# A change to a kernel

A Trainium2 kernel in Tile. Each change is traced through the code before it is run; then its result is given, and at the end why.

## The inputs

From the reference program:

~~~python
D_MODEL = 1024
BATCH = 1
SEQ = 1024
DEPTH = 1
EPS = 1e-6
NEG_INF = -1e30
Q_BLOCK = 128
MLA_HEADS = 8
MLA_NOPE = 64
MLA_ROPE = 32
MLA_V = 64
MLA_Q_RANK = 384
MLA_KV_RANK = 256
ROPE_THETA = 10000.0
NSA_HEADS = 8
NSA_KV_HEADS = 2
NSA_REP = NSA_HEADS // NSA_KV_HEADS
NSA_DH = 64
L_CMP = 32
D_CMP = 16
CMP_HID = 128
L_SEL = 64
N_SEL = 16
W_WIN = 512
D_MIX = MLA_HEADS * MLA_V + NSA_HEADS * NSA_DH
NSA_KV = NSA_KV_HEADS * NSA_DH
D_IN = MLA_Q_RANK + MLA_KV_RANK + MLA_ROPE + NSA_HEADS * NSA_DH + 6 * NSA_KV + 3 * NSA_HEADS
D_FF = 2816
CONV_W = 3
kernel_name = 'mla_nsa_hybrid_convffn'
_drawn_inputs = setup_inputs
def setup_inputs(seed: int = 0) -> dict:
    key = jax.random.key(seed)
    ks = jax.random.split(key, 20)
    f32 = jnp.float32
    L = DEPTH
    def nrm(k, shape, fan_in):
        return jax.random.normal(k, shape, f32) * (fan_in ** -0.5)
    def gain(k, shape):
        return 1.0 + 0.01 * jax.random.normal(k, shape, f32)
    return {
        'x': jax.random.normal(ks[0], (BATCH, SEQ, D_MODEL), f32),
        'attn_norm': gain(ks[1], (L, D_MODEL)),
        'w_in': nrm(ks[2], (L, D_MODEL, D_IN), D_MODEL),
        'q_norm': gain(ks[3], (L, MLA_Q_RANK)),
        'kv_norm': gain(ks[4], (L, MLA_KV_RANK)),
        'w_uq': nrm(ks[5], (L, MLA_Q_RANK, MLA_HEADS * (MLA_NOPE + MLA_ROPE)), MLA_Q_RANK),
        'w_ukv': nrm(ks[6], (L, MLA_KV_RANK, MLA_HEADS * (MLA_NOPE + MLA_V)), MLA_KV_RANK),
        'cmp_pos_k': 0.1 * jax.random.normal(ks[7], (L, L_CMP, NSA_DH), f32),
        'cmp_pos_v': 0.1 * jax.random.normal(ks[8], (L, L_CMP, NSA_DH), f32),
        'cmp_k_w1': nrm(ks[9], (L, L_CMP, NSA_DH, CMP_HID), L_CMP * NSA_DH),
        'cmp_k_w2': nrm(ks[10], (L, CMP_HID, NSA_DH), CMP_HID),
        'cmp_v_w1': nrm(ks[11], (L, L_CMP, NSA_DH, CMP_HID), L_CMP * NSA_DH),
        'cmp_v_w2': nrm(ks[12], (L, CMP_HID, NSA_DH), CMP_HID),
        'w_o': nrm(ks[13], (L, D_MIX, D_MODEL), D_MIX),
        'ffn_norm': gain(ks[14], (L, D_MODEL)),
        'w_up': nrm(ks[15], (L, D_MODEL, 2 * D_FF), D_MODEL),
        'conv_w': nrm(ks[16], (L, CONV_W, 2 * D_FF), CONV_W),
        'conv_b': 0.01 * jax.random.normal(ks[17], (L, 2 * D_FF), f32),
        'w_down': nrm(ks[18], (L, D_FF, D_MODEL), D_FF),
        'final_norm': gain(ks[19], (D_MODEL,)),
    }
def setup_inputs(seed=0):
    import zlib
    import numpy as np
    out = dict(_drawn_inputs(seed))
    spreads = {}
    factors = {'attn_norm': 8.0,
     'q_norm': 8.0,
     'kv_norm': 8.0,
     'cmp_pos_k': 8.0,
     'ffn_norm': 32.247,
     'conv_b': 32.195,
     'final_norm': 32.258,
     'cmp_pos_v': 8.0}
    for name, (base, spread) in spreads.items():
        noise = np.random.default_rng([zlib.crc32(name.encode()), seed]).standard_normal(out[name].shape)
        drawn = base * np.exp(spread * noise) if base else spread * noise
        out[name] = jnp.asarray(drawn.astype(out[name].dtype))
    for name, factor in factors.items():
        out[name] = (out[name] * factor).astype(out[name].dtype)
    return out
~~~

## The kernel

This version passes the check below. Parts that the changes do not touch are left out, as marked.

~~~python
from contextlib import ExitStack
import numpy as np
import concourse.bass as bass
import concourse.tile as tile
from concourse import mybir
from concourse._compat import with_exitstack
F32 = mybir.dt.float32
F32R = mybir.dt.float32r
AF = mybir.ActivationFunctionType
OP = mybir.AluOpType
AX = mybir.AxisListType.X
PSUM = bass.MemoryType.PSUM
DRAM = bass.MemoryType.DRAM
P = 128
T = 1024
DM = 1024
NQ = T // P
KD = DM // P
RANK_Q, RANK_KV = 384, 256
NF = 2816 // P
EPS = 1e-6
BIG = 1e30
TOP = 3e38
NCMP = 63
MLA_SCALE = 96 ** -0.5
SLOPES = [2.0 ** -(h + 1) for h in range(8)]
C_AN, C_QN, C_KVN, C_FN, C_ON = 0, 8, 11, 13, 21
C_CW, C_CB = 29, 29 + 3 * 2 * NF
C_PK = C_CB + 2 * NF
C_PV = C_PK + 32
C_QS = C_PV + 32
C_SL = C_QS + 4
NPRM = C_SL + 8
NS = 37
NW = 3
NT = 4
NH = 10
WARM = 8
FIRST = 1
RC, RR = (6, 0), (6, 2)
@with_exitstack
def body(ctx: ExitStack, tc: tile.TileContext, io, out):
    nc = tc.nc
    sb = ctx.enter_context(tc.tile_pool(name="sb", bufs=1))
    ps = ctx.enter_context(tc.tile_pool(name="ps", bufs=1, space=PSUM))
    dr = ctx.enter_context(tc.tile_pool(name="dr", bufs=1, space=DRAM))
    uid = [0]
    def nm(s):
        uid[0] += 1
        return f"{s}{uid[0]}"
    def big(shape, dt=F32, name="s"):
        return sb.tile(shape, dt, name=nm(name), tag="s", bufs=NS)
    def half(shape, dt=F32, name="h"):
        return sb.tile(shape, dt, name=nm(name), tag="h", bufs=NH)
    def const(shape, dt=F32, name="c"):
        return sb.tile(shape, dt, name=name, bufs=1)
    def wide(shape, dt=F32, name="wt"):
        return sb.tile(shape, dt, name=nm(name), tag="wt", bufs=NT)
    def small(shape, tag, bufs, dt=F32):
        return sb.tile(shape, dt, name=nm(tag), tag=tag, bufs=bufs)
    def psA():
        return ps.tile([P, 2, 512], F32, name=nm("A"), tag="A", bufs=2)
    def psB():
        return ps.tile([P, 512], F32, name=nm("B"), tag="B", bufs=3)
    mm = nc.tensor.matmul
    act = nc.scalar.activation
    dve = nc.vector
    pool = nc.gpsimd
    load = nc.sync.dma_start
    move = nc.sync.dma_start
    side = nc.gpsimd.dma_start
    def f(t):
        return t.bitcast(F32)
    def sub(e, o, a, b):
        if e == "dve":
            dve.tensor_tensor(out=o, in0=a, in1=f(b), op=OP.subtract)
        else:
            pool.tensor_tensor(out=o, in0=a, in1=f(b), op=OP.subtract)
    def split(x, he="act", le="pool", new=big):
        hi, lo = new(list(x.shape), F32R, "hi"), new(list(x.shape), F32R, "lo")
        if he == "act":
            act(hi, x, AF.Copy)
        else:
            dve.tensor_copy(hi, x)
        sub(le, lo, x, hi)
        return hi, lo
    def split_g(x, g):
        hi, lo = big(list(x.shape), F32R, "hi"), big(list(x.shape), F32R, "lo")
        act(hi, x, AF.Copy, scale=g)
        dve.scalar_tensor_tensor(lo, x, g, f(hi), op0=OP.mult, op1=OP.subtract)
        return hi, lo
    prm = const([P, NPRM], name="prm")
    nc.scalar.dma_start(prm[:, :C_CW], io["prm"][:, :C_CW])
    ident = const([P, P], name="ident")
    sel = small([8, 4, P], "sel", 1)
    ones = const([P, P], name="ones")
    dve.memset(ones, 1.0)
    def col(c, n=1):
        return prm[:, c:c + n]
    def load_w(ap, shape):
        w = sb.tile(shape, F32, name=nm("w"), tag="w", bufs=NW)
        with tc.issue_after(turn[load]):
            load(w, ap)
        return w
    def halves(t):
        return [t[:, 0:512], t[:, 512:1024]]
    clock, pend = [0], []
    def later(n, fn):
        pend.append((clock[0] + n, fn))
    def tick():
        clock[0] += 1
        run_now = [x for x in pend if x[0] <= clock[0]]
        pend[:] = [x for x in pend if x[0] > clock[0]]
        for _, fn in run_now:
            fn()
    def flush():
        while pend:
            tick()
    turn = {}
    def sumsq(acc, x, first, e=None):
        if first:
            act(acc, x, AF.Square)
            return
        s = big(list(x.shape), name="sq")
        act(s, x, AF.Square)
        (e or pool).tensor_tensor(out=acc, in0=s, in1=acc, op=OP.add)
    def rms_cols(accs, n):
        cs = []
        count = accs[0].shape[-1] // P
        for c in range(0, count, 4):
            w = min(4, count - c)
            b = psB()
            for k in range(w):
                for i, acc in enumerate(accs):
                    step = mm(b[:, k:k + 1], acc[:, (c + k) * P:(c + k + 1) * P], ones[:, 0:1],
                              start=i == 0, stop=i == len(accs) - 1)
                    turn["rms"] = step.ins
            v, t = [small([P, 4], n_, 2)[:, :w] for n_ in ("rmv", "rmt")]
            r = small([P, 4], "rmr", 10)[:, :w]
            dve.tensor_scalar(v, b[:, :w], 1.0 / n, EPS, op0=OP.mult, op1=OP.add)
            act(t, v, AF.Sqrt)
            dve.reciprocal(r, t)
            dve.scalar_tensor_tensor(t, r, -0.5, r, op0=OP.mult, op1=OP.mult)
            dve.tensor_tensor(out=t, in0=t, in1=v, op=OP.mult)
            dve.scalar_tensor_tensor(r, t, 1.5, r, op0=OP.add, op1=OP.mult)
            cs += [r[:, k:k + 1] for k in range(w)]
        return cs
    def rms_rows(rs, cs):
        for c in range(0, len(cs), 4):
            w = min(4, len(cs) - c)
            b = psB()
            for k in range(w):
                step = mm(b[:, k * P:(k + 1) * P], cs[c + k].to_broadcast([P, P]), ident, start=True, stop=True)
                turn["rms"] = step.ins
            if rs is None:
                return b[:, :w * P]
            dve.tensor_copy(rs[:, c * P:(c + w) * P], b[:, :w * P])
    def mm3(outs, wh, wl, hs, ls, start, stop):
        n = len(outs)
        for c in range(n):
            mm(outs[c], wh, hs[c], start=start, stop=False)
            mm(outs[c], wh, ls[c], start=False, stop=False)
        for c in range(n):
            mm(outs[c], wl, hs[c], start=False, stop=stop)
    def evac_scaled(outs, scale, rs, name="z"):
        t = big([P, T], name=name)
        for c in range(2):
            dve.scalar_tensor_tensor(t[:, c * 512:(c + 1) * 512], outs[c], scale, rs[:, c * 512:(c + 1) * 512],
                                     op0=OP.mult, op1=OP.mult)
        return t
    def distance(shape, pattern, base, name, new):
        d = new(shape, name=name)
        pool.iota(d, pattern=pattern, base=base, channel_multiplier=1, allow_small_or_imprecise_dtypes=True)
        return d
    def mask_into(d, op, lim):
        m = big(list(d.shape), name="m")
        pool.tensor_scalar(m, d, lim, BIG, op0=op, op1=OP.mult)
        pool.tensor_tensor(out=d, in0=d, in1=m, op=OP.add)
    M_KC, M_VC, M_KS, M_KW, M_QN, M_CQ, M_CKV = 0, 1, 2, 3, 4, 8, 11
# ... lines 180 to 182 left out
    first_w = [{} for _ in range(3)]
    warm = psB()
    act(sq[:, 0:1], ones[:, 0:1], AF.Copy)
    for _ in range(WARM):
        mm(warm[:, :P], ones, ones, start=True, stop=True)
    def in_turn(dma, dst, src):
        if dma in turn:
            with tc.issue_after(turn[dma]):
                turn[dma] = dma(dst, src).ins
        else:
            turn[dma] = dma(dst, src).ins
    def first_weights(m, k0, n, new, new_parts, e, dma):
        t, w = new([P, n, P], name="w0"), new_parts([P, 2, n, P], F32R, "w0p")
        in_turn(dma, t, io["w_in"][m][:, k0:k0 + n])
        def parts():
            act(w[:, 0], t, AF.Copy)
            sub(e, w[:, 1], t, w[:, 0])
        for k in range(n):
            first_w[m][k0 + k] = w[:, 0, k], w[:, 1, k]
        return parts
    def x_tile(k, s):
        n = s.stop - s.start
        x = big([P, n], name="x")
        in_turn(load, x, io["xT"][k * P:(k + 1) * P, s])
        def parts():
            h, l = split_g(x, col(C_AN + k))
            for c in range(0, n, 512):
                xh[k].append(h[:, c:c + 512])
                xl[k].append(l[:, c:c + 512])
        def squares():
            sumsq(sq[:, s], x, k == 0, dve if k > 2 else pool)
        return parts, squares
# ... lines 215 to 242 left out
    for m in range(3):
        if m < 2:
            a = psA()
            groups.append([a[:, 0], a[:, 1]])
        else:
            groups.append([psB(), psB()])
    first_z = []
    for k in range(KD):
        for m in range(3):
            with ExitStack() as stack:
                if "rms" in turn:
                    stack.enter_context(tc.issue_after(turn.pop("rms")))
                mm3(groups[m], *first_w[m][k], xh[k], xl[k], k == 0, k == KD - 1)
            if k == KD - 1:
# ... lines 257 to 262 left out
    ksw_d = dr.tile([2, P, T], F32, name="kswd")
    qn_d = dr.tile([P, 4, T], F32, name="qnd")
    move(ksw_d[0], ks_t)
    class Dense:
        def __init__(self, ap, done, mw=P):
            self.ap, self.done, self.mw = ap, done, mw
        def prep(self):
            self.w = split(load_w(self.ap, [P, KD, self.mw]), new=wide)
        def run(self):
            wh, wl = self.w
            a = psA()
            o = [a[:self.mw, 0], a[:self.mw, 1]]
            for k in range(KD):
                mm3(o, wh[:, k], wl[:, k], xh[k], xl[k], k == 0, k == KD - 1)
                tick()
            self.done(o)
    def run_items(items, ahead=2):
        for j in range(min(ahead, len(items))):
            items[j].prep()
        for j, it in enumerate(items):
            it.run()
            if j + ahead < len(items):
                items[j + ahead].prep()
# ... lines 286 to 289 left out
    def compress(src, pos0, w1n, w2n, put, t0):
        st = {}
        def gather():
# ... lines 293 to 296 left out
            for j in range(2):
                for g in range(2):
                    v = src[64 * g:64 * g + 64, :]
                    for par in range(2):
# ... lines 301 to 304 left out
                        e.tensor_tensor(out=bt[j][64 * par:64 * par + 64, :, g, :], in0=a,
                                        in1=pos[:, :, None].to_broadcast([64, 8, 63]), op=OP.add)
        def first():
            b = psB()
            for j in range(16):
                mm(b[:, :126], st["w1"][j // 8][:, j % 8], st["bt"][j // 8][:, j % 8].rearrange("p g n -> p (g n)"),
                   start=j == 0, stop=j == 15)
            st["hid"] = hid = half([P, 2, 63], name="hid")
            act(hid.rearrange("p g n -> p (g n)"), b[:, :126], AF.Gelu_apprx_tanh)
# ... lines 314 to 316 left out
    def put_k(hid, w2):
        b = psB()
        for g in range(2):
            mm(b[64 * g:64 * g + 64, :63], w2, hid[:, g], start=True, stop=True)
        for g in range(2):
            dve.tensor_copy(kcb[64 * g:64 * g + 64, 64 * g:64 * g + 63], b[64 * g:64 * g + 64, :63])
    def put_v(hid, w2):
        b = psB()
        for g in range(2):
            mm(b[64 * g:64 * g + 63, :64], hid[:, g], w2, start=True, stop=True)
        for g in range(2):
            dve.tensor_copy(vcb[64 * g:64 * g + 63, 64 * g:64 * g + 64], b[64 * g:64 * g + 63, :64])
# ... lines 329 to 333 left out
    q_d = dr.tile([8, 2, 96, T], F32, name="qd")
    k_d = dr.tile([8, 2, 64, T], F32, name="kd")
    kr_d = dr.tile([2, 32, T], F32, name="krd")
    def rotate(t, n):
        w = big([P, T], name="sw")
        dve.stream_shuffle(out=w[:n], in_=t[:n], mask=[(j + 16) % 32 for j in range(32)])
        for c in range(2):
            s = slice(c * 512, (c + 1) * 512)
            pool.tensor_tensor(out=t[:n, s], in0=t[:n, s], in1=rope[0][c][:n], op=OP.mult)
            dve.tensor_tensor(out=w[:n, s], in0=w[:n, s], in1=rope[1][c][:n], op=OP.mult)
            pool.tensor_tensor(out=t[:n, s], in0=t[:n, s], in1=w[:n, s], op=OP.add)
    def split_rows(t, n, le="dve", new=wide):
        h, l = new([P, T], F32R, "hi"), new([P, T], F32R, "lo")
        act(h[:n], t[:n], AF.Copy)
        (dve if le == "dve" else pool).tensor_tensor(out=l[:n], in0=t[:n], in1=f(h)[:n], op=OP.subtract)
        return h, l
    def done_kw(o):
        t = evac_scaled(o, 1.0, rs_x)
        move(ksw_d[1], t)
    def done_gr(o):
# ... lines 354 to 357 left out
        act(e1[0:24], e1[0:24], AF.Exp, scale=-1.0)
        dve.tensor_scalar(e1[0:24], e1[0:24], 1.0, None, op0=OP.add)
        def rope_k():
            for j in range(2):
                rope.append([half([P, 512], name="rope") for _ in range(2)])
                for c in range(2):
                    load(rope[j][c], io["rope"][:, j, c * 512:(c + 1) * 512])
            rotate(kr, 32)
            later(5, rope_put)
        def rope_put():
            for j, t in enumerate(split_rows(kr, 32)):
                move(kr_d[j], f(t)[0:32])
        later(4, rope_k)
    lat = {n: dict(t=[], acc=big([P, T], name="acc"), rs=big([P, T], name="rs" + n)) for n in ("q", "kv")}
    def latent(n, m0, count, rank, gain):
        def done(o):
            L = lat[n]
# ... lines 375 to 377 left out
            i = len(L["t"]) - 1
            L.setdefault("parts", []).append(None)
            def parts():
                L["parts"][i] = split_g(t, col(gain + i))
# ... lines 382 to 386 left out
    def q_tile(r):
        def done(o):
            move(qn_d[:, r], evac_scaled(o, col(C_QS + r), rs_x))
        return Dense(io["w_in"][M_QN + r], done)
    vsw = [big([P, 4, 256], name="vsw") for _ in range(2)]
    class Values:
        def prep(self):
            self.w = [split(load_w(io["w_v"][:, 4 * j:4 * j + 4], [P, 4, 256])) for j in range(2)]
        def run(self):
            for i in range(NQ):
                b = psB()
                c, s = i // 4, slice(i % 4 * P, (i % 4 + 1) * P)
                for k in range(KD):
                    vh, vl = self.w[k // 4][0][:, k % 4], self.w[k // 4][1][:, k % 4]
                    mm(b[:, :256], xh[k][c][:, s], vh, start=k == 0, stop=False)
                    mm(b[:, :256], xh[k][c][:, s], vl, start=False, stop=False)
                    mm(b[:, :256], xl[k][c][:, s], vh, start=False, stop=k == KD - 1)
                act(vsw[i // 4][:, i % 4], b[:, :256], AF.Copy, scale=rc_x[i])
                tick()
                tick()
    wts = {}
    def weights(n, ap, kt, w):
        def go(k):
            wts.setdefault(n, []).append(split(load_w(ap[k * P:(k + 1) * P], [P, w])))
        return [lambda k=k: go(k) for k in range(kt)]
    items = [Dense(io["w_in"][M_KW], done_kw), Dense(io["w_gr"], done_gr, 64)]
    items += latent("q", M_CQ, 3, RANK_Q, C_QN)
    items += [q_tile(r) for r in range(4)] + [Values()]
    items += latent("kv", M_CKV, 2, RANK_KV, C_KVN)
    for j, fn in enumerate(weights("q", io["w_uq"], 3, 768)):
        later(100 + 2 * j, fn)
    def masks():
        d_win = distance([P, 640], [[-1, 640]], 512, "dwin", const)
        mask_into(d_win, OP.is_lt, 0.0)
        mask_into(d_win, OP.is_ge, 512.0)
        d_cmp = distance([P, NQ, 64], [[P, NQ], [-16, 64]], -31, "dcmp", const)
        mask_into(d_cmp, OP.is_lt, 0.0)
        dist.update(win=d_win, cmp=d_cmp)
    def mask_sel():
        dist["sel"] = d_sel = distance([P, T], [[-1, T]], T - P, "dsel", big)
        mask_into(d_sel, OP.is_lt, 0.0)
    dist = {}
    later(50, masks)
    later(75, mask_sel)
    run_items(items)
    def proj(n, m, scale):
        w, L = wts[n], lat[n]
        a = psA()
        o = [a[:, 0], a[:, 1]]
        xs = L["parts"]
        for k in range(len(xs)):
            mm3(o, w[k][0][:, m * P:(m + 1) * P], w[k][1][:, m * P:(m + 1) * P], halves(xs[k][0]), halves(xs[k][1]),
                k == 0, k == len(xs) - 1)
            tick()
        return evac_scaled(o, scale, L["rs"], name="pr")
    vm = [big([P, 2, 512], name="v") for _ in range(4)]
    def mla_value(i):
        b = psB()
        s = slice(i * P, (i + 1) * P)
        ckv = lat["kv"]["parts"]
        for k in range(2):
            wh, wl = wts["kv"][k]
            mm(b, ckv[k][0][:, s], wh[:, 512:1024], start=k == 0, stop=False)
            mm(b, ckv[k][0][:, s], wl[:, 512:1024], start=False, stop=False)
            mm(b, ckv[k][1][:, s], wh[:, 512:1024], start=False, stop=k == 1)
        act(vm[i // 2][:, i % 2], b, AF.Copy, scale=lat["kv"]["rc"][i])
        tick()
    def put_rows(t, dst, m, le, new=wide):
        for j, t in enumerate(split_rows(t, P, le, new)):
            move(dst[2 * m:2 * m + 2, j, 0:64, :], f(t))
    def put_rope(t, m):
        for j, t in enumerate(split_rows(t, P)):
            move(q_d[4 * m:4 * m + 4, j, 64:96, :], f(t))
    for j, fn in enumerate(weights("kv", io["w_ukv"], 2, 1024)):
        later(4 + 3 * j, fn)
    for m in range(4):
        t = proj("q", m, -MLA_SCALE)
        later(1, lambda t=t, m=m: put_rows(t, q_d, m, "pool" if m % 2 else "dve"))
    for m in range(2):
        t = proj("q", 4 + m, -MLA_SCALE)
        later(2, lambda t=t: rotate(t, P))
        later(9, lambda t=t, m=m: put_rope(t, m))
    kd = {}
    def dup(j, g):
        t = sb.tile([P, T], F32, name=nm("kw"), tag="w", bufs=NW)
        for q in range(2):
            load(t[64 * q:64 * q + 64], ksw_d[j][64 * g:64 * g + 64])
        kd[j, g] = split(t)
    for j in range(2):
        for g in range(2):
            later(1 + 3 * g + 10 * j, lambda j=j, g=g: dup(j, g))
    used = {"act": 0.0, "dve": 0.0}
    def copy_out(o, b, n):
        ca, cd = 0.06 + n * 0.83e-3, 0.08 + n * 1.04e-3
        if used["act"] + ca <= used["dve"] + cd:
            act(o, b, AF.Copy)
            used["act"] += ca
        else:
            dve.tensor_copy(o, b)
            used["dve"] += cd
    class Unit:
        def __init__(self, rows, value, sink):
            self.rows, self.value, self.sink = rows, value, sink
            self.pt = {}
            self.nb = [r["n"] // P for r in rows]
        def products(self, y):
            r = self.rows[y]
            n = r["n"]
            r["seg"] = seg = 1 if n <= 512 else 2
            w = n // seg
            r["a"] = a = psA()
            passes = r["passes"]()
            for j, (lh, rh) in enumerate(passes):
                for s in range(seg):
                    mm(a[:, s, :w], lh, rh[:, s * w:(s + 1) * w], start=j == 0, stop=j == len(passes) - 1)
        def soften(self, y):
            r = self.rows[y]
            n, seg = r["n"], r["seg"]
            r["p"] = p = big([P, n], name="p")
            low = small([P, 1], "low", 8)
            dve.tensor_tensor_reduce(out=p.rearrange("p (a b) -> p a b", a=seg), in0=r["a"][:, :seg, :n // seg],
                                     in1=r["d"].rearrange("p (a b) -> p a b", a=seg), scale=r["scale"], scalar=TOP,
                                     op0=OP.add, op1=OP.min, accum_out=low)
            act(p, p, AF.Exp, bias=low, scale=-1.0, accum_out=r["total"])
            used["dve"] += 0.1 + n * 1.04e-3
            used["act"] += 0.3 + n * 0.83e-3
        def turn(self, y, q):
            x, z = divmod(y, 2)
            n = min(4, self.nb[y] - 4 * q)
            if n <= 0:
                return
            b = psB()
            for k in range(n):
                nc.tensor.transpose(b[:, k * P:(k + 1) * P], self.rows[y]["p"][:, (4 * q + k) * P:(4 * q + k + 1) * P],
                                    ident)
            if (x, q) not in self.pt:
                self.pt[x, q] = big([P, 4, 2, P], name="pt")
            copy_out(self.pt[x, q][:, :n, z, :], b[:, :n * P].rearrange("p (k c) -> p k c", k=n), n * P)
        def values(self, part, parts):
            last = max(self.nb)
            lo, hi = last * part // parts, last * (part + 1) // parts
            if part == 0:
                self.o = ps.tile([P, 512], F32, name=nm("O"), tag="O", bufs=1)
            o = self.o
            for k in range(lo, hi):
                for x in range(2):
                    z = 0 if k < self.nb[2 * x] else 1
                    mm(o[64 * x:64 * x + 64, z * P:2 * P], self.value(x, k), self.pt[x, k // 4][:, k % 4, z:, :],
                       start=k == 0, stop=k == last - 1, skip_group_check=True)
            if part == parts - 1:
                self.sink(o[:, :2 * P])
    LAG, PARTS = 4, 3
    def attend(groups):
        rows, pre, at = [], {}, {}
        for group in groups:
            todo = [[(u, y) for y in range(4)] for u, _ in group]
            rest = [r for t in todo[1:] for r in t]
            k = len(rest) // 4
            order = []
            for y in range(4):
                order += [todo[0][y]] + rest[k * y:k * y + k]
            for u, extra in group:
                first = len(rows) + order.index((u, 0))
                final = len(rows) + order.index((u, 3))
                for d, fn in extra:
                    if d == "end":
                        at.setdefault(final + LAG + PARTS + 1, []).append(fn)
                    else:
                        (pre if d <= 0 else at).setdefault(max(0, first + d), []).append(fn)
            rows += order
        end = len(rows)
        n = 0
        while n < end + LAG + PARTS + 1 or any(k >= n for k in at):
            t = rows[n - LAG] if 0 <= n - LAG < end else None
            for fn in pre.pop(n, []):
                fn()
            if n < end:
                u, y = rows[n]
                u.products(y)
            if t:
                t[0].turn(t[1], 0)
            if n < end:
                u.soften(y)
            if t:
                t[0].turn(t[1], 1)
                if t[1] == 3:
                    for part in range(PARTS):
                        at.setdefault(n + 1 + part, []).insert(
                            0, lambda v=t[0], part=part: v.values(part, PARTS))
            for fn in at.pop(n, []):
                fn()
            n += 1
    spill_n = dr.tile([P, 4, T], F32, name="spill_n")
    neg_slope = col(C_SL, 8)
    plan = []
    def nsa_tile(i):
        q = slice(i * P, (i + 1) * P)
        st = {}
        def fetch():
            st["qn"] = half([P, 4, P], name="qn")
            load(st["qn"], qn_d[:, :, q])
        def prep():
            st["tot"] = small([P, 24], "tot", 3)
            st["raw"] = [half([P, 4, P], name="raw") for _ in range(3)]
            if "qn" not in st:
                st["qn"] = load_w(qn_d[:, :, q], [P, 4, P])
            qn = st["qn"]
            st["qs"] = qs = wide([P, 2, 4, P], F32R, "qs")
            for g in range(2):
                a, b = slice(64 * g, 64 * g + 64), slice(64 - 64 * g, 128 - 64 * g)
                act(qs[a, g], qn[a], AF.Copy)
                dve.tensor_tensor(out=qs[b, g], in0=qn[a], in1=f(qs)[a, g], op=OP.subtract)
        def cmp_scores():
            b = psB()
            for r in range(4):
                mm(b[:, r * P:(r + 1) * P], st["qn"][:, r], kcb, start=True, stop=True)
            st["s"] = s = half([P, 8, 64], name="sc")
            dve.tensor_tensor(out=s, in0=b.rearrange("p (h n) -> p h n", h=8),
                              in1=dist["cmp"][:, i:i + 1, :].to_broadcast([P, 8, 64]), op=OP.add)
            low = small([P, 8], "lowc", 3)
            dve.tensor_reduce(out=low, in_=s, op=OP.min, axis=AX)
            pool.tensor_tensor(out=s, in0=s, in1=low[:, :, None].to_broadcast([P, 8, 64]), op=OP.subtract)
            pool.tensor_tensor(out=s, in0=s, in1=neg_slope[:, :, None].to_broadcast([P, 8, 64]), op=OP.mult)
        def cmp_exp():
            s = st["s"]
            act(s, s, AF.Exp)
            dve.tensor_reduce(out=st["tot"][:, 0:8].rearrange("p (g r) -> p r g", g=2),
                              in_=s.rearrange("p (r g) n -> p r g n", r=4), op=OP.add, axis=AX)
        def cmp_turn():
            b = psB()
            s = st["s"].rearrange("p (r g) n -> p r (g n)", r=4)
            for r in range(4):
                nc.tensor.transpose(b[:, r * P:(r + 1) * P], s[:, r], ident)
            st["tc"] = t = half([P, 512], name="tc")
            copy_out(t, b, 512)
        def cmp_values():
            b = psB()
            mm(b, vcb, st["tc"], start=True, stop=True)
            copy_out(st["raw"][0].rearrange("p r c -> p (r c)"), b, 512)
        def finish():
            b = psB()
            nc.tensor.transpose(b[:24, :P], st["tot"], ident)
            r = small([24, P], "rn", 2)
# ... lines 630 to 633 left out
            scr = dr.tile([24, P], F32, name=nm("scr"))
# ... lines 635 to 645 left out
        def unit(br, rp):
# ... lines 647 to 650 left out
            for g in range(2):
                for r in (2 * rp, 2 * rp + 1):
                    h = 4 * g + r
                    def passes(g=g, r=r):
                        return [(st["qs"][:, g, r], kd[j, g][p][:, kb * P:]) for p in range(2)]
                    rows.append(dict(passes=passes, n=n, d=d[:, d.shape[1] - n:], scale=SLOPES[h], total=None, h=h))
            def value(g, k):
                k += kb
                return vsw[k // 4][:, k % 4, v0 + 64 * g:v0 + 64 * g + 64]
            def sink(o):
                copy_out(st["raw"][br][:, 2 * rp:2 * rp + 2, :].rearrange("p r c -> p (r c)"), o, 256)
            u = Unit(rows, value, sink)
            def totals():
                for row in rows:
                    c = 8 * br + row["h"]
                    row["total"] = st["tot"][:, c:c + 1]
# ... lines 667 to 680 left out
    spill_m = dr.tile([4, P, T], F32, name="spill_m")
    ms = {}
    def mla_mask():
        ms["d"] = big([P, T], name="dmla")
        pool.iota(ms["d"], pattern=[[-1, T]], base=T - P, channel_multiplier=1, allow_small_or_imprecise_dtypes=True)
        pool.tensor_scalar(ms["d"], ms["d"], 0.0, BIG, op0=OP.is_lt, op1=OP.mult)
    ot = [[None, None] for _ in range(KD)]
    final = {}
    def put_ot(k, c, x):
        ot[k][c] = t = big([P, 2, 512], F32R, "ot")
        act(t[:, 0], x, AF.Copy)
        sub("dve", t[:, 1], x, t[:, 0])
    def fetch_ot(k):
        x = load_w(spill_n[:, k - 4] if k >= 4 else spill_m[k], [P, T])
        for c in range(2):
            put_ot(k, c, halves(x)[c])
    def mla_pair(p):
        st = {}
        def prep():
            st["tot"] = small([P, 2, 2, 4], "totm", 2)
            st["raw"] = big([P, T], name="rawm")
            st["k"] = []
            for a in range(2):
                two = [big([P, T], F32R, "kk") for _ in range(2)]
                for j in range(2):
                    load(f(two[j])[0:64], k_d[2 * p + a, j])
                    load(f(two[j])[64:96], kr_d[j])
                st["k"].append(two)
# ... lines 709 to 711 left out
            def queries():
                ut["q"] = qt = wide([P, 2, 2, 2, P], F32R, "qt")
                for a in range(2):
                    for j in range(2):
                        load(f(qt)[0:96, a, j].rearrange("p a b -> p (a b)"),
                             q_d[2 * p + a, j, :, 2 * u * P:(2 * u + 2) * P])
            def totals():
                for y, row in enumerate(rows):
                    i = 2 * u + y % 2
                    row["total"] = st["tot"][:, i // 4, y // 2, i % 4:i % 4 + 1]
                    row["d"] = ms["d"][:, T - row["n"]:]
            for a in range(2):
                for z in range(2):
                    def passes(a=a, z=z):
                        qh, ql = ut["q"][0:96, a, 0, z], ut["q"][0:96, a, 1, z]
                        kh, kl = st["k"][a]
                        return [(qh, kh[0:96]), (qh, kl[0:96]), (ql, kh[0:96])]
                    rows.append(dict(passes=passes, n=(2 * u + z + 1) * P, scale=1.0))
            def value(a, k):
                c = (2 * p + a) * 64
                return vm[k // 2][:, k % 2, c:c + 64]
            def sink(o):
                copy_out(st["raw"][:, 2 * u * P:(2 * u + 2) * P], o, 256)
            return Unit(rows, value, sink), [(-6, queries), (-1, totals)]
        def finish(c):
            b = psB()
            t = slice(c * 512, (c + 1) * 512)
            nc.tensor.transpose(b[:8, :P], st["tot"][:, c].rearrange("p a i -> p (a i)"), ident)
# ... lines 740 to 742 left out
            if p == 3:
                b = psB()
                for j in range(4):
                    mm(b[:, j * P:(j + 1) * P], sel[:, j], r, start=True, stop=True)
                dve.tensor_tensor(out=raw, in0=raw, in1=b, op=OP.mult)
            else:
                scr = dr.tile([8, P], F32, name=nm("scm"))
# ... lines 750 to 778 left out
    for p in range(1, 4):
        plan += [[u] for u in mla_pair(p)]
    plan[0][0][1].pop(0)[1]()
    first = plan[0][0][1].pop(0)[1]
    for m in range(4):
        t = proj("kv", m, 1.0)
# ... lines 785 to 791 left out
    x2_d = dr.tile([KD, P, T], F32, name="x2d")
    order = [4, 5, 6, 7, 0, 1, 2, 3]
    def cut(c):
        return slice(c * 512, (c + 1) * 512)
    def acc3(b, wh, wl, h, l, start, stop, skip=False):
        mm(b, wh, h, start=start, stop=False, skip_group_check=skip)
        mm(b, wh, l, start=False, stop=False, skip_group_check=skip)
        mm(b, wl, h, start=False, stop=stop, skip_group_check=skip)
    class Half:
        def __init__(self, c):
            self.c, self.x, self.pairs, self.parts = c, [], [], {}
            self.sq = half([P, 512], name="sq2")
        def fetch(self, j):
            self.pairs.append(big([P, 2, 512], name="x2"))
            load(self.pairs[j], io["xT"][2 * j * P:(2 * j + 2) * P, cut(self.c)].rearrange("(k p) t -> p k t", k=2))
        def put(self, m, b):
            x = self.pairs[m // 2][:, m % 2]
            dve.tensor_tensor(out=x, in0=b, in1=x, op=OP.add)
            nc.scalar.dma_start(x2_d[m][:, cut(self.c)], x)
            if m < KD - 1:
                sumsq(self.sq, x, m == 0)
            else:
                t = half([P, 512], name="sq")
                act(t, x, AF.Square)
                dve.tensor_tensor(out=self.sq, in0=t, in1=self.sq, op=OP.add)
            self.x.append(x)
        def cols(self):
            self.rc = rms_cols([self.sq], DM)
        def rows(self):
            self.rs = half([P, 512], name="rs2")
            rms_rows(self.rs, self.rc)
        def norm(self, m, split_it=True):
            x = self.x[m]
            dve.scalar_tensor_tensor(x, x, col(C_FN + m), self.rs, op0=OP.mult, op1=OP.mult)
            if split_it:
                if m % 2 == 0:
                    self.parts[m // 2] = [big([P, 2, 512], F32R, n) for n in ("nh", "nl")]
                h, l = [t[:, m % 2] for t in self.parts[m // 2]]
                act(h, x, AF.Copy)
                sub("dve" if m % 2 else "pool", l, x, h)
    h0, h1 = Half(0), Half(1)
    wo_w = []
    def wo_prep(m, new=wide):
        wo_w.append(split(load_w(io["w_o"][m % KD], [P, KD, P]), le="dve" if m % 2 or m >= KD else "pool", new=new))
    def wo_tiles(h, ms):
        if ms[-1] % 2 and ms[-1] < KD - 1:
            h.fetch(ms[-1] // 2 + 1)
        ws = [wo_w.pop(0) for _ in ms]
        bs = [psB() for _ in ms]
        for ks in (order[:-1], order[-1:]):
            for m, b, (wh, wl) in zip(ms, bs, ws):
# ... lines 843 to 845 left out
                    tick()
        for m, b in zip(ms, bs):
            h.put(m, b)
    hid_d = [dr.tile([P, T], F32, name=nm("hidd")) for _ in range(NF)]
    def conv(m, x, o, n):
        w = [col(C_CW + j * 2 * NF + m) for j in range(3)]
        later(n, lambda: act(o, x, AF.Identity, bias=col(C_CB + m), scale=w[2]))
        later(n + 3, lambda: dve.scalar_tensor_tensor(o[:, 1:], x[:, :T - 1], w[1], o[:, 1:], op0=OP.mult, op1=OP.add))
        later(n + 6, lambda: dve.scalar_tensor_tensor(o[:, 2:], x[:, :T - 2], w[0], o[:, 2:], op0=OP.mult, op1=OP.add))
    def gated(m, xg, xu, gate_first):
        g, u = [big([P, T], name="hc") for _ in range(2)]
        conv(m, xg, g, 4 if gate_first else 7)
        conv(NF + m, xu, u, 8 if gate_first else 3)
        def product():
            act(g, g, AF.Silu)
            h = big([P, T], name="hid")
            pool.tensor_tensor(out=h, in0=g, in1=u, op=OP.mult)
            move(hid_d[m], h)
        later(15, product)
    combined = {}
    def combine(name, j):
        x0, x1 = h0.pairs, h1.pairs
        o, a, b = {"t3": lambda: (x1[2 + j], x1[2 + j], x1[j]), "t1": lambda: (x1[j], x1[j], x0[j]),
                   "t2": lambda: (x1[2 + j], x1[2 + j], x0[j]), "t4": lambda: (x0[2 + j], x0[2 + j], x1[2 + j])}[name]()
        dve.tensor_tensor(out=o, in0=a, in1=b, op=OP.add if name == "t2" else OP.subtract)
        combined[name, j] = split(o, le="pool" if j else "dve")
    def tokens(name, k):
        if name[0] == "t":
            h, l = combined[name, k // 2]
        else:
            h, l = (h0, h1)[int(name[2]) - 1].parts[k // 2 + 2 * (int(name[1]) - 1)]
        return h[:, k % 2], l[:, k % 2]
    class Weights:
        def __init__(self, m):
            self.m, self.sums = m, {}
        def fetch(self, tag="w", bufs=NW):
            g, u = [sb.tile([P, KD, P], F32, name=nm("w"), tag=tag, bufs=bufs) for _ in range(2)]
            load(g, io["w_up"][self.m])
            load(u, io["w_up"][NF + self.m])
            self.blocks = dict(a11=g[:, 0:4], a12=g[:, 4:8], a21=u[:, 0:4], a22=u[:, 4:8])
        def get(self, n):
            if n in self.blocks:
                return self.blocks[n]
            a, b, op, e = dict(s1=("a21", "a22", OP.add, dve), s2=("s1", "a11", OP.subtract, pool),
                               s3=("a11", "a21", OP.subtract, dve), s4=("a12", "s2", OP.subtract, pool))[n]
            x, y = self.get(a), self.get(b)
            self.blocks[n] = t = half([P, 4, P], name="ws")
            e.tensor_tensor(out=t, in0=x, in1=y, op=op)
            return t
        def parts(self, j, new):
            x = self.get(("a11", "s2", "a12", "s3", "s1", "a22", "s4")[j])
            t = new([P, 2, 4, P], F32R, "wp")
            act(t[:, 0], x, AF.Copy)
            sub("dve" if j % 2 else "pool", t[:, 1], x, t[:, 0])
            return t
    def block_product(o, w, j, start, stop):
        for k in range(4):
            h, l = tokens(("b11", "t2", "b21", "t3", "t1", "t4", "b22")[j], k)
            acc3(o, w[:, 0, k], w[:, 1, k], h, l, start and k == 0, stop and k == 3, True)
            tick()
    class Pair:
        def __init__(self, m):
            self.m, self.w, self.ops, self.early = m, Weights(m), {}, {}
            self.b = self.c = None
        def fetch_early(self):
            self.we = Weights(self.m)
            self.we.fetch("s", NS)
        def prep_early(self):
            for j in (6, 3):
                self.early[j] = self.we.parts(j, big)
        def run_early(self):
            self.q = big([P, 2, 512], name="q")
            a = psA()
            for i, j in enumerate((6, 3)):
                block_product(a[:, i], self.early[j], j, True, True)
            act(self.q, a, AF.Copy)
        def prep(self, j):
            if j == 0:
                self.w.fetch()
            self.ops[j] = self.w.parts(j, big if j % 2 else wide)
        def run(self, j):
            if j == 0:
                self.a = psA()[:, 0]
                self.out = [big([P, T], name="hg") for _ in range(2)]
            if j == 1:
                self.b = psB()
            if j == 4:
                self.c = psB()
            o = (self.a, self.b, self.a, self.b, self.c, self.b, self.c)[j]
            block_product(o, self.ops.pop(j), j, j in (0, 1, 4), j == 2 or j > 4)
            hg, hu = self.out
            def add(x, y, z=o):
                dve.tensor_tensor(out=x, in0=z, in1=y, op=OP.add)
                return x
            if j == 0:
                self.p1 = half([P, 512], name="p1")
                act(self.p1, o, AF.Copy)
            elif j == 1:
                self.u2 = add(half([P, 512], name="u2"), self.p1)
                if self.early:
                    self.u3 = half([P, 512], name="u3")
                    dve.tensor_tensor(out=self.u3, in0=self.u2, in1=self.q[:, 1], op=OP.add)
                    add(self.q[:, 1], self.p1, self.q[:, 1])
            elif j == 2:
                act(hg[:, :512], o, AF.Copy)
            elif j == 3:
                self.u3 = add(half([P, 512], name="u3"), self.p1)
            elif j == 4:
                add(hu[:, 512:], self.u3)
                if self.early:
                    dve.tensor_tensor(out=self.u2, in0=self.u2, in1=self.q[:, 0], op=OP.add)
                    add(hg[:, 512:], self.u2)
            elif j == 5:
                add(hu[:, :512], self.q[:, 1] if self.early else self.p1)
                if self.early:
                    gated(self.m, hg, hu, True)
            else:
                add(hg[:, 512:], self.u2)
                gated(self.m, hg, hu, False)
    EARLY = 3
    pairs = [Pair(m) for m in range(NF)]
    steps = [(p, j) for p in pairs for j in range(7) if p.m >= EARLY or j not in (6, 3)]
    AHEAD = 6
    F0, F1 = 1, 4
    def prep(n):
        if n < len(steps):
            steps[n][0].prep(steps[n][1])
    KF = NF // 2
    LOADS, PARTS_AHEAD, HELD, SKEW = 4, 2, 3, 2
    def side_by_side(y, x):
        r = [(y, k) for k in range(SKEW)]
        for k in range(KF):
            r += [(x, k)] + ([(y, k + SKEW)] if k + SKEW < KF else [])
        return r
    down = [("2", k) for k in range(KF)] + side_by_side("6", "5") + side_by_side("1", "7")
    down += [("4", k) for k in range(KF)] + [("3", k) for k in range(KF)]
    live, ops, acc, res = {}, {}, {}, {}
    def fetch_down(i):
        if i >= len(down):
            return
        name, k = down[i]
        top, bottom = [io["w_down"][(j * KF + k) * P:(j * KF + k + 1) * P] for j in range(2)]
        def get(n, ap):
            live[n, k] = t = half([P, 512], name=n)
            load(t, ap)
        if name in "23":
            get("a12", bottom[:, :512])
        if name in "24":
            get("b21", hid_d[KF + k][:, :512])
        if name in "64":
            get("a22", bottom[:, 512:])
        if name in "61":
            live["row", k] = load_w(top, [P, DM])
        if name == "6":
            live["b1", k] = big([P, T], name="b1")
            load(live["b1", k], hid_d[k])
            if k % 2 == 0:
                t = big([P, 2, 512], name="b22")
                live["b22", k], live["b22", k + 1] = t[:, 0], t[:, 1]
            load(live["b22", k], hid_d[KF + k][:, 512:])
    def prep_down(i):
        if i >= len(down):
            return
        name, k = down[i]
        def tt(e, o, a, op, b):
            e.tensor_tensor(out=o, in0=a, in1=b, op=op)
        add, minus = OP.add, OP.subtract
        g = {n: live[n, k] for n in ("row", "a12", "a22", "b1", "b21", "b22", "st", "s2", "s3") if (n, k) in live}
        if "row" in g:
            a11, a21 = halves(g["row"])
        if "b1" in g:
            b11, b12 = halves(g["b1"])
        if name == "2":
            a, b = g["a12"], g["b21"]
        elif name == "6":
            live["st", k] = st = big([P, 2, 512], name="st")
            if k % 2 == 0:
                t = big([P, 2, 512], name="s2")
                live["s2", k], live["s2", k + 1] = t[:, 0], t[:, 1]
            a, b = live["s2", k], half([P, 512], name="t2")
            tt(dve, st[:, 0], a21, add, g["a22"])
            tt(dve, st[:, 1], b12, minus, b11)
            tt(pool, a, st[:, 0], minus, a11)
            tt(dve, b, g["b22"], minus, st[:, 1])
            tt(dve, b12, g["b22"], minus, b12)
        elif name == "5":
            a, b = g["st"][:, 0], g["st"][:, 1]
        elif name == "1":
            live["s3", k] = half([P, 512], name="s3")
            tt(dve, live["s3", k], a11, minus, a21)
            a, b = a11, b11
        elif name == "7":
            a, b = g["s3"], b12
        elif name == "4":
            a, b = g["a22"], g["b21"]
            tt(dve, b, b, minus, b11)
        else:
            a, b = g["s2"], g["b22"]
            tt(dve, a, g["a12"], minus, a)
        ops[name, k] = wide([P, 2, 512], F32R, "wp"), big([P, 2, 512], F32R, "bp")
        for e, x, t in (("pool", a, ops[name, k][0]), ("dve", b, ops[name, k][1])):
            act(t[:, 0], x, AF.Copy)
            sub(e, t[:, 1], x, t[:, 0])
        if name == "1":
            tt(pool, b11, b11, add, b12)
    def banks(name):
        if name in "614":
            return [psB() for _ in range(3)] + [ps.tile([P, 512], F32, name=nm("O"), tag="O", bufs=1)]
        a = [psA(), psA()]
        return [a[m // 2][:, m % 2] for m in range(4)]
    def block_tiles(name):
        res[name] = [big([P, 2, 512], name=name) for _ in range(2)]
    def at(name, m):
        return res[name][m // 2][:, m % 2]
    def x2_into(t, m, c):
        load(t, x2_d[m:m + 2, :, cut(c)].rearrange("k p t -> p k t"))
    def sum_into(e, o, a, b):
        e.tensor_tensor(out=o, in0=a, in1=b, op=OP.add)
    def plus_x2(name, j, m, c):
        t = load_w(x2_d[m:m + 2, :, cut(c)].rearrange("k p t -> p k t"), [P, 2, 512])
        sum_into(pool, res[name][j], res[name][j], t)
    class Out:
        def __init__(self):
            self.sq = half([P, 512], name="sq3")
            self.first = True
        def add(self, x):
            if self.first:
                act(self.sq, x, AF.Square)
            else:
                t = half([P, 512], name="sq")
                act(t, x, AF.Square)
                sum_into(pool, self.sq, t, self.sq)
            self.first = False
    outs = {}
    def before(name):
        if name == "2":
            block_tiles("c11")
            for j in range(2):
                x2_into(res["c11"][j], 2 * j, 0)
        elif name == "4":
            block_tiles("c21")
            for j in range(2):
                x2_into(res["c21"][j], 4 + 2 * j, 0)
    def after(name):
        b = acc.pop(name)
        if name == "2":
            for m in range(4):
                sum_into(dve, at("c11", m), b[m], at("c11", m))
        elif name in "65":
            block_tiles("p" + name)
            for m in range(4):
                act(at("p" + name, m), b[m], AF.Copy)
        elif name == "1":
            block_tiles("p1")
            for m in range(4):
                act(at("p1", m), b[m], AF.Copy)
                sum_into(dve, at("p6", m), b[m], at("p6", m))
            block_tiles("c12")
            for j in range(2):
                sum_into(dve, res["c12"][j], res["p6"][j], res["p5"][j])
                later(2 + 4 * j, lambda j=j: sum_into(dve, res["c11"][j], res["c11"][j], res["p1"][j]))
        elif name == "7":
            for m in range(4):
                sum_into(dve, at("p6", m), b[m], at("p6", m))
            for j in range(2):
                later(2 + 4 * j, lambda j=j: sum_into(dve, res["c21"][j], res["c21"][j], res["p6"][j]))
                later(4 + 4 * j, lambda j=j: sum_into(dve, res["p5"][j], res["p5"][j], res["p6"][j]))
                later(16 + 4 * j, lambda j=j: plus_x2("p5", j, 4 + 2 * j, 1))
                later(48 + 4 * j, lambda j=j: plus_x2("c12", j, 2 * j, 1))
            outs[0] = Out()
            for m in range(4):
                later(30 + 2 * m, lambda m=m: outs[0].add(at("c11", m)))
        elif name == "4":
            for m in range(4):
                sum_into(dve, at("c21", m), b[m], at("c21", m))
            for m in range(4):
                later(2 + 2 * m, lambda m=m: outs[0].add(at("c21", m)))
            later(14, lambda: res.update(rc=rms_cols([outs[0].sq], DM)))
            def rows():
                res["rs"] = big([P, 512], name="rs3")
                rms_rows(res["rs"], res["rc"])
            later(20, rows)
            for m in range(KD):
                later(20 + 2 * m, lambda m=m: finish("c11" if m < 4 else "c21", m % 4, m, slice(0, 512), res["rs"], 0))
            outs[1] = Out()
            for m in range(4):
                later(12 + 2 * m, lambda m=m: outs[1].add(at("p5", m)))
            for m in (2, 3):
                later(20 + m, lambda m=m: act(at("p5", m), at("p5", m), AF.Copy, scale=col(C_ON + 4 + m)))
    def finish(name, j, m, s, rs, c):
        x = at(name, j)[:, s]
        dve.scalar_tensor_tensor(x, x, col(C_ON + m), rs, op0=OP.mult, op1=OP.mult)
        if m % 2:
            put_out(m - 1, c, s, res[name][j // 2][:, :, s])
    def put_out(m, c, s, y):
        move(out[m * P:(m + 2) * P, cut(c)][:, s].rearrange("(k p) t -> p k t", k=2), y)
    def tail():
        held = [ops.pop(("3", k)) for k in range(KF - HELD, KF)]
        b = acc.pop("3")
        rc, rs = {}, {}
        def cols(t):
            rc[t] = rms_cols([outs[1].sq[:, t * 256:(t + 1) * 256], sq[t]], DM)
        sq = {}
        for t in range(2):
            s = slice(t * 256, (t + 1) * 256)
            for m in (0, 2, 1, 3):
# ... lines 1152 to 1161 left out
                if t == 1 and m == 2:
                    cols(0)
        rs[0] = rms_rows(None, rc[0])
        cols(1)
        for t in range(2):
            s = slice(t * 256, (t + 1) * 256)
            if t:
                rs[1] = rms_rows(None, rc[1])
            r = half([P, 256], name="rst")
            act(r, rs[t], AF.Copy)
            y = res["p5"][1][:, :, s]
            pool.tensor_tensor(out=y, in0=y, in1=r[:, None, :].to_broadcast([P, 2, 256]), op=OP.mult)
            for m in range(KD - 2):
                finish("c12" if m < 4 else "p5", m % 4, m, s, rs[t], 1)
# ... lines 1176 to 1218 left out
    for i, (name, k) in enumerate(down):
# ... lines 1220 to 1223 left out
        if k == 0:
            before(name)
            acc[name] = banks(name)
        a, b = ops.pop((name, k))
        for m in range(4):
            w = slice(m * P, (m + 1) * P)
# ... lines 1230 to 1235 left out
def layout(inputs):
    a = {k: np.asarray(v) for k, v in inputs.items()}
    f4 = np.float32
    def cols(v):
        return np.asarray(v, f4).reshape(-1, P).T
# ... lines 1241 to 1245 left out
    tiles = [kc, vc, ks, kw]
    tiles += [np.concatenate([qn[64 * r:64 * r + 64], qn[64 * (4 + r):64 * (4 + r) + 64]]) for r in range(4)]
    tiles += [cq[128 * i:128 * i + 128] for i in range(3)] + [ckv[128 * i:128 * i + 128] for i in range(2)]
    def ktiles(m):
        return m.reshape(-1, P, m.shape[1]).transpose(1, 0, 2)
# ... lines 1251 to 1290 left out
    inv = f4(1.0) / f4(10000.0) ** (np.arange(0, 32, 2, dtype=f4) / f4(32))
    ang = np.arange(T, dtype=f4)[:, None] * inv[None, :]
    c, s = np.cos(ang).T, np.sin(ang).T
    d["rope"] = np.stack([np.tile(np.concatenate([c, c]), (4, 1)), np.tile(np.concatenate([-s, s]), (4, 1))], 1)
    return {k: np.ascontiguousarray(v, f4) for k, v in d.items()}
def kernel(**inputs):
    import concourse.bacc as bacc
    from concourse.bass_utils import run_bass_kernel_spmd
    arrays = layout(inputs)
    nc = bacc.Bacc("TRN2", target_bir_lowering=False, num_devices=1)
    io = {n: nc.dram_tensor(f"in_{n}", a.shape, F32, kind="ExternalInput").ap() for n, a in arrays.items()}
    out = nc.dram_tensor("out_t", (DM, T), F32, kind="ExternalOutput").ap()
    with tile.TileContext(nc) as tc:
        body(tc, io, out)
    r = run_bass_kernel_spmd(nc, [{f"in_{n}": a for n, a in arrays.items()}], core_ids=[0])
    return np.ascontiguousarray(r.results[0]["out_t"].T)[None]
~~~

## The check

Each version is built for the chip and then run in the instruction-level simulator with its race detector on. The run must end, and the outputs must be finite and agree with the reference within bounds. A version can fail by a data race, a semaphore race, a deadlock, NaN or inf, wrong values, a read of memory that it has not written, or a refusal by the build. The simulator fills memory that was never written with NaN and refuses most reads of bytes that still belong to an earlier tile. Tile gives a tile its slot at its first write; tiles of one tag take their slots in the order in which the code first writes them, while other ready work may be reordered; a deadlock over slots is found when the kernel is built. The race detector takes semaphore waits and drains, with what follows from them, as order. Queue order serves between TensorE's matmuls and transposes, except in the row-tile case below; on another engine it does not order a compute instruction's write after an earlier compute instruction's read, whatever the distance. It also counts as data races, when nothing orders them, two engines on one PSUM bank and 32-partition quadrant, reads included; two matmuls from different row tiles of one tiling mode into one bank and quadrant; and two Pool instructions in which different Q7 cores both read or both write the same 16 partitions, the cores being counted from each operand's start partition. A wait on an engine's compute instruction covers its earlier compute instructions. Most reads of SBUF or PSUM bytes last written under another tensor's name are refused, padding included.

## Change 1, to the kernel above

~~~diff
--- before.py
+++ after.py
@@ -61,7 +61,7 @@
     def psA():
         return ps.tile([P, 2, 512], F32, name=nm("A"), tag="A", bufs=2)
     def psB():
-        return ps.tile([P, 512], F32, name=nm("B"), tag="B", bufs=3)
+        return ps.tile([P, 512], F32, name=nm("B"), tag="B", bufs=2)
     mm = nc.tensor.matmul
     act = nc.scalar.activation
     dve = nc.vector
@@ -526,7 +526,7 @@
             last = max(self.nb)
             lo, hi = last * part // parts, last * (part + 1) // parts
             if part == 0:
-                self.o = ps.tile([P, 512], F32, name=nm("O"), tag="O", bufs=1)
+                self.o = ps.tile([P, 512], F32, name=nm("O"), tag="O", bufs=2)
             o = self.o
             for k in range(lo, hi):
                 for x in range(2):
@@ -928,7 +928,7 @@
                 self.a = psA()[:, 0]
                 self.out = [big([P, T], name="hg") for _ in range(2)]
             if j == 1:
-                self.b = psB()
+                self.b = ps.tile([P, 512], F32, name=nm("O"), tag="O", bufs=2)
             if j == 4:
                 self.c = psB()
             o = (self.a, self.b, self.a, self.b, self.c, self.b, self.c)[j]
@@ -1050,7 +1050,7 @@
             tt(pool, b11, b11, add, b12)
     def banks(name):
         if name in "614":
-            return [psB() for _ in range(3)] + [ps.tile([P, 512], F32, name=nm("O"), tag="O", bufs=1)]
+            return [psB() for _ in range(3)] + [ps.tile([P, 512], F32, name=nm("O"), tag="O", bufs=2)]
         a = [psA(), psA()]
         return [a[m // 2][:, m % 2] for m in range(4)]
     def block_tiles(name):
~~~

### Trace

1. Hunks, in order.
 - `psB`: tag "B" goes from `bufs=3` to `bufs=2`; shape [P, 512] F32 is unchanged, one 2 KiB bank per slot.
 - `Unit.values`: tag "O" goes from `bufs=1` to `bufs=2`.
 - `Pair.run`, `j == 1`: `self.b` moves from tag "B" to a [P, 512] tile of tag "O".
 - `banks`: the fourth tile of "6", "1" and "4" keeps tag "O" with `bufs=2`; the other three still come from `psB()`.

2. PSUM space. Before: A is 2 slots of 2 banks = 4, B 3, O 1, in all 8 banks. After: 4 + 2 + 2 = 8. Each partition holds 8 banks of 2 KiB, so this fits exactly. All three printed "O" calls use `bufs=2`, so the tag is consistent.

3. `Unit.values`: does a second O slot alter an order? The first matmul of the next unit may now precede the `copy_out` in the sink of the previous one, in another bank. Reader and writer are then on different banks, and Tile orders accesses within each tile. Nothing is lost here.

4. `Pair.run`: which slots are live together? `self.b` accumulates at `j` = 1, 3, 5 and is read by `add` after each of them; `self.c` runs at 4 and 6 from tag "B"; `self.a` comes from A at 0 and 2. Step order for a late pair is 0 to 6, so one O and one B are live per pair. At the next pair, `j == 1` takes the second O slot while the old one closes. Operands stay legal: TensorE writes PSUM, and VectorE adds one PSUM input to SBUF ones. This closes on its own counts: at most two pairs overlap a slot, and each release depends only on earlier code.

5. Earlier B users. `put_k`, `put_v`, `cmp_scores`, `turn`, `mla_value` and `Values` each fill one tile and read it before another is needed, so two slots only cut overlap. In the opening, `groups.append([psB(), psB()])` holds both B slots through k = 0..7 for m = 2. `rms_cols` also takes a `psB()`, and its matmul is recorded in `turn["rms"]`, after which a group product is issued. Whether that call falls while the two tiles are open is in left-out lines, so no verdict rests on it. `wo_tiles` makes `len(ms)` B tiles; the caller's list is also not printed.

6. `banks("6")`: `[psB() for _ in range(3)]` asks for three B tiles, call them B0, B1, B2, with two slots. The schedule is `down = [("2", k)...] + side_by_side("6", "5") + ...`. With SKEW = 2 and KF = 11 the order is (6,0), (6,1), (5,0), (6,2), (5,1), (6,3), (5,2), ... up to (6,10), (5,9), (5,10). Banks are taken at `k == 0`, and each entry runs `for m in range(4)` over its one popped operand pair. The bodies of the matmuls at 1230-1235 are left out, but `after("6")` reads `b[m]` for all four m and the loop has k outside m.

7. First trip, (6,0): m = 0 first-writes B0 and m = 1 first-writes B1; m = 2 needs a slot for B2. B0 is released only after its last accessor, the `act(at("p" + name, m), b[m], AF.Copy)` in `after("6")`. That copy reads the sum over k = 0..10, so it needs the (6,10) product.

8. Could the scheduler put B2's matmuls off, finish B0 with k = 1..10, copy it out and then start B2? Each entry's weight operand is `wide([P, 2, 512], F32R, "wp")`, tag "wt" with NT = 4. The tile of (6,0) is read by m = 2 too, so it stays held while B2 has no slot; so do those of (6,1), (6,2), (6,3). The "5" entries use A tiles and can release theirs. In write order the slots go to (6,0), (6,1), (5,0), (6,2); (5,1) takes the slot of (5,0), and (6,3) the slot of (5,1). All four are then held by "6" entries, and (5,2) cannot be placed, nor anything after it, (6,10) included.

9. The cycle: B2 waits for B0's release; that waits for (6,10); that waits for a "wt" slot; that waits for the m = 2 products of (6,0), which write B2. Strict code order on PE gives the same cycle sooner. The O slot gained does not help, since only the fourth tile uses that tag.

10. `banks("1")` and `banks("4")` repeat the pattern: three B tiles over two slots, all open from k = 0 to k = 10.

11. Ranking: no conflict of banks or values was found that comes before this. The slot cycle in step 9 holds on every schedule, and a slot deadlock is found when the kernel is built, before any simulation. If the left-out opening lines also hold three B tiles, the kind of failure is the same. Forecast: deadlock over slots of tag "B" in the down projection.

Verdict before the run: it deadlocks (chance of passing: 2 in 100).

### Result

The version deadlocked.

~~~text
DeadlockException: Deadlock detected!
Tile B61_324 (needed by I-325, InstMatmult from kernel.py::135) is waiting for a slot of tag 'B' of pool 'ps' (bufs=2); all of that tag's slots are held by B59_208, B60_209.
Tile A88_433 (needed by I-434, InstMatmult from kernel.py::161) is waiting for a slot of tag 'A' of pool 'ps' (bufs=2); all of that tag's slots are held by A57_206, A58_207.
Tile w101_582 (needed by I-583, InstDMACopy from kernel.py::103) is waiting for a slot of tag 'w' of pool 'sb' (bufs=3); all of that tag's slots are held by w89_458, w90_460, w95_502.
Tile hi96_504 (needed by I-506, InstActivation from kernel.py::82) is waiting for a slot of tag 'wt' of pool 'sb' (bufs=4); all of that tag's slots are held by hi83_423, hi86_429, lo84_424, lo87_430.
If the tiles on a line above must be live at the same time, raise bufs= for their tag or give some of them another tag.
  line 1303, in kernel: with tile.TileContext(nc) as tc:
~~~

## Trying a fix

B61_324 waits for its first matmul, I-325 at line 135, in `rms_cols`. Both "B" slots are held by B59_208 and B60_209, numbered right after A57_206 and A58_207: the opening's two `psA()` groups, then `[psB(), psB()]`. Those stay open from k = 0 to `KD - 1`. Two held plus one needed is three; `bufs=2` in `psB` set it off. The A88, w101 and hi96 waits are likely consequences. A repair must move a long-lived tile to "O", idle in the opening. Both group tiles move, leaving "B" free for norms. `banks` has the shortage of steps 6 to 9 and takes two of each tag. `wo_tiles` holds `len(ms)` tiles across ticks and alternates tags.

~~~diff
--- before.py
+++ after.py
@@ -63,4 +63,6 @@
     def psB():
         return ps.tile([P, 512], F32, name=nm("B"), tag="B", bufs=2)
+    def psO():
+        return ps.tile([P, 512], F32, name=nm("O"), tag="O", bufs=2)
     mm = nc.tensor.matmul
     act = nc.scalar.activation
@@ -246,5 +248,5 @@
             groups.append([a[:, 0], a[:, 1]])
         else:
-            groups.append([psB(), psB()])
+            groups.append([psO(), psO()])
     first_z = []
     for k in range(KD):
@@ -838,5 +840,5 @@
             h.fetch(ms[-1] // 2 + 1)
         ws = [wo_w.pop(0) for _ in ms]
-        bs = [psB() for _ in ms]
+        bs = [psB() if j % 2 else psO() for j in range(len(ms))]
         for ks in (order[:-1], order[-1:]):
             for m, b, (wh, wl) in zip(ms, bs, ws):
@@ -1051,5 +1053,5 @@
     def banks(name):
         if name in "614":
-            return [psB() for _ in range(3)] + [ps.tile([P, 512], F32, name=nm("O"), tag="O", bufs=2)]
+            return [psB(), psB(), psO(), psO()]
         a = [psA(), psA()]
         return [a[m // 2][:, m % 2] for m in range(4)]
~~~

The opening then holds two O tiles and leaves both B slots to the norm. Each of "6", "1" and "4" holds two B and two O, exactly the slots there are; PSUM stays at 4 + 2 + 2 = 8 banks. For two outputs, `wo_tiles` takes one O and one B, so a norm inside a tick still has a slot. The risk is its unprinted caller: if it overlaps an attention unit with three outputs, O needs three. A pass is likely. Chance of passing: 84 in 100.

The patched version passed the check.

The run confirms that four slots over "B" and "O" suffice for every caller, the printed and left-out ones; the patched version was not run on a chip. The patch cures the fault and keeps both counts of the change and `self.b` on "O". The hunks for `banks` and `wo_tiles` were not run alone; `wo_tiles` is a precaution resting on an unprinted caller. That a repair "must move a long-lived tile" is too strict: placing the norm's tiles on "O" instead would also meet the shortage in the opening; that was not run. It gives up part of the spare "O" slot, now shared with those tiles.

## Why change 1 failed

The rule: a tile keeps its slot until its last accessor, so a tag needs as many slots as it has tiles open at once in an order that the code forces. Here the message gives the two holders and the waiter. What keeps the holders open is not printed in full: the call of `rms_cols` and the copies out of the group stand in left-out lines. The same lines stand in the passing kernel, protected by `bufs=3`: two for the group and one for the norm.

On a chip. The build stops while the instructions are being ordered, so no program exists and nothing reaches a chip.

The trace in hindsight. The outcome was reached by a wrong cause first: step 11's "deadlock over slots of tag "B" in the down projection" names the wrong place. Step 5 had the true site, with both B slots held "through k = 0..7" and `rms_cols` also taking a `psB()`, but left it open because the call is not printed; the message's holders settle that doubt. Steps 6 to 10, three B tiles over two slots in `banks`, recount correctly, but the build stopped earlier, so that cycle was not run. The patched version does not have it: `banks` takes two tiles of each tag there. Step 2's sum of 8 banks holds.

To carry over. When a change lowers a tag's `bufs`, list the tiles of that tag that the code holds open at once, and check whether a helper called while they are open asks for one more before any of them can be released.
